# A change to a kernel

A Trainium2 kernel in raw Bass. Each change is traced through the code before it is run; then its result is given, and at the end why.

## The inputs

From the reference program:

~~~python
D_MODEL = 1024
BATCH = 1
SEQ = 256
DEPTH = 2
HEAD_DIM = 64
GRID_W = 64
Q_BLOCK = 128
EPS = 1e-6
NEG_BIG = -1e30
F_MIN = 1e-6
A_HEADS = 6
A_KV_HEADS = 2
ROPE_THETA = 10000.0
B_HEADS = 4
B_KEY_DIM = 64
B_CHUNK = 64
C_HEADS = 6
C_KV_HEADS = 2
C_BRANCHES = ((128, 1), (512, 4), (2048, 16))
D_FF = 2816
CONV_W = 3
A_W = A_HEADS * HEAD_DIM
B_W = B_HEADS * HEAD_DIM
B_K = B_HEADS * B_KEY_DIM
C_W = C_HEADS * HEAD_DIM
MIX_W = A_W + B_W + C_W
SPLITS = (A_W, A_KV_HEADS * HEAD_DIM, A_KV_HEADS * HEAD_DIM,
          B_K, B_K, B_K, B_W, B_W,
          C_W, C_KV_HEADS * HEAD_DIM, C_KV_HEADS * HEAD_DIM)
IN_W = sum(SPLITS)
CONV_CH = 512
CONV_K = 3
FOX_HEADS = 8
FOX_WIDTH = FOX_HEADS * HEAD_DIM
EVEN_IN = 3 * CONV_CH + 3 * FOX_WIDTH + FOX_HEADS
NSA_GROUPS = 4
NSA_HPG = 4
NSA_HEADS = NSA_GROUPS * NSA_HPG
NSA_WIDTH = NSA_HEADS * HEAD_DIM
NSA_KV = NSA_GROUPS * HEAD_DIM
CMP_LEN = 32
CMP_STRIDE = 16
SLC_LEN = 64
SLC_TOPN = 16
WINDOW = 512
SLC_QCHUNK = 16
def setup_inputs(seed=0):
    out = dict(first_inputs(seed))
    for name, value in second_inputs(seed + 1).items():
        if name != "x":
            out[name + "_2"] = value
    return out
def setup_inputs(seed=0):
    import zlib
    import numpy as np
    out = dict(_drawn_inputs(seed))
    spreads = {}
    factors = {'norm_g': 4.089,
     'a_q_norm': 8.0,
     'a_k_norm': 8.0,
     'b_out_norm': 8.0,
     'c_q_norm': 8.0,
     'c_k_norm': 8.0,
     'conv_b': 5.767,
     'ada_b_2': 5.015,
     'norm_g_2': 2.739,
     'even_q_g_2': 56.248,
     'even_k_g_2': 56.525,
     'odd_b_gate_2': 64.0,
     'odd_q_g_2': 47.817,
     'odd_k_g_2': 43.206,
     'odd_cmp_pos_2': 50.295,
     'rel_table_2': 26.28,
     'even_b_f_2': 30.912,
     'odd_cmp_w1_2': 3.312,
     'odd_cmp_w2_2': 2.738,
     'peer_w_q_2': 3.102,
     'peer_keys_2': 3.149,
     'peer_u_2': 3.807,
     'peer_v_2': 3.122}
    for name, (base, spread) in spreads.items():
        noise = np.random.default_rng([zlib.crc32(name.encode()), seed]).standard_normal(out[name].shape)
        drawn = base * np.exp(spread * noise) if base else spread * noise
        out[name] = jnp.asarray(drawn.astype(out[name].dtype))
    for name, factor in factors.items():
        out[name] = (out[name] * factor).astype(out[name].dtype)
    return out
~~~

## The kernel

This version passes the check below. Parts that the changes do not touch are left out, as marked.

~~~python
import math
from contextlib import ExitStack
import numpy as np
import concourse.bass as bass
from concourse import mybir
F32 = mybir.dt.float32
BF16 = mybir.dt.bfloat16
U32 = mybir.dt.uint32
ALU = mybir.AluOpType
ACT = mybir.ActivationFunctionType
AX = mybir.AxisListType
P = 128
D = 1024
T = 256
HD = 64
DC = D // P
TT = T // P
DEPTH = 2
# ... lines 19 to 22 left out
FC = FF // P
GRID_W = 64
SCALE = HD ** -0.5
UNIT = 1024
RING = 8
ADA_RING = 4
ADA = 6 * DC
N_CMP, CMP_LEN, CMP_STRIDE = 15, 32, 16
NSA_H, REL_BUCKETS, REL_MAX = 16, 32, 128
# ... lines 32 to 35 left out
PH, NK, TOPK = 8, 128, 16
U_IN, U_OUT, U_UP, U_DOWN = 22, DC, 2 * FC, FC
# ... lines 38 to 42 left out
B_PEER = (B_FOX + U_FOX + U_PQ, B_FOX + U_FOX + U_PQ + 2 * NK + U_NSA + U_PQ)
B_NSA = B_PEER[0] + 2 * NK
# ... lines 45 to 50 stand in the diff
        for name, k in (("ng1", DC), ("ng2", DC), ("cw0", 2 * FC), ("cw1", 2 * FC), ("cw2", 2 * FC), ("cb", 2 * FC),
                        ("aq", 1), ("ak", 1), ("cq", 1), ("ck_lo", 1), ("ck_hi", 1), ("bo", 1), ("lb", 4)):
# ... lines 53 to 60 left out
        at[name] = n
        n += k
    return at, n
# ... lines 64 to 71 stand in the diff
N_ALIBI, N_LM, N_CAUSAL = 6 * 384, 7 * P, 384
def constants():
# ... lines 74 to 79 left out
    rot = np.zeros((P, P))
# ... lines 81 to 127 left out
    one = np.zeros((REL_BUCKETS + 1, 2 * T), np.float32)
    for k in range(REL_BUCKETS):
        one[k] = (b == k) & (n >= 0)
    one[REL_BUCKETS] = n < 0
# ... lines 132 to 141 left out
def lay_out(x):
    A = np.asarray
# ... lines 144 to 187 left out
        at, cols = r * (REL_BUCKETS + 1), slice(r * NSA_H, (r + 1) * NSA_H)
# ... lines 189 to 205 left out
        rows = g["w_out"][l].reshape(16, HD, D)
# ... lines 207 to 239 left out
    rows = g["odd_w_out_2"][0].reshape(16, HD, D)
# ... lines 241 to 251 left out
    out["small"] = np.ascontiguousarray(np.concatenate([bd[0], bd[1], keys[0].reshape(P, -1), keys[1].reshape(P, -1)], 1))
    u = g["peer_u_2"].reshape(DEPTH, NK, NK, DC, P)
# ... lines 254 to 259 stand in the diff
    with ctx:
        sb = lambda name, shape, dt=F32: ctx.enter_context(nc.sbuf_tensor(name, shape, dt))
        sems = {}
        def sem(name):
            if name not in sems:
                sems[name] = ctx.enter_context(nc.semaphore(name))
            return sems[name]
# ... lines 267 to 273 stand in the diff
        std = sb("std", [P, T])
        rstd = sb("rstd", [P, T])
# ... lines 276 to 281 left out
        extra = sb("extra", [P, 2 * UNIT])
        arena = sb("arena", [P, 128 * T])
        top = [0]
        def place(*shape):
            n = int(np.prod(shape))
            v = arena[:, top[0]:top[0] + n]
            top[0] += n
            assert top[0] <= 128 * T, top[0]
            if len(shape) == 1:
                return v
            names = "abcde"[:len(shape)]
            return v.rearrange(f"p ({' '.join(names)}) -> p {' '.join(names)}", **dict(zip(names[1:], shape[1:])))
        const = lambda name: consts[:, CONST[name][0]:CONST[name][1]]
        ident, ones, blk, rot = const("ident"), const("ones"), const("blk"), const("rot")
        cos, sin, iota, half, lvl = const("cos"), const("sin"), const("iota"), const("half"), const("lvl")
        sel8 = const("sel8").rearrange("p (h m) -> p h m", h=8)
        cmask = const("cmask").rearrange("p (t n) -> p t n", t=TT)
# ... lines 299 to 314 left out
        after_levels, top[0] = top[0], levels
# ... lines 316 to 321 left out
        top[0] = after_levels
# ... lines 323 to 336 left out
        top[0] = mixers
# ... lines 338 to 340 left out
        top[0] = levels
        ada_first = [place(D) for _ in range(6)]
        top[0] = mixers
        ada_first += [place(D) for _ in range(10)]
        assert len(ada_first) == 16
        late_row = hT[:, 0:4].rearrange("p c t -> p (c t)")
        late_junk = hT[:, 4:8].rearrange("p c t -> p (c t)")
        ada_slot = lambda n: ada_first[n] if n < 16 else (ada[:, n % 4] if n % 4 < 2 else extra[:, (n % 2) * D:(n % 2 + 1) * D])
        top[0] = mixers
# ... lines 350 to 355 left out
        top[0] = mixers
# ... lines 357 to 362 left out
        top[0] = 0
        relc = place(2 * T + REL_W)
        bias = place(NSA_H, T)
# ... lines 366 to 372 left out
        kzc = place(2, 2, N_CMP)
        gates = place(TT, 48)
# ... lines 375 to 409 stand in the diff
        gate_banks = [[lev[k][:, :] for k in range(2)], [four[:, 1024 * k:1024 * (k + 1)] for k in range(2)]]
        S = lambda u: lev[0][:, 512 * (u % 2):512 * (u % 2) + 512].rearrange("p (h k) -> p h k", h=2)
# ... lines 412 to 414 left out
        def plan(name, n, first=0):
# ... lines 416 to 457 left out
        freed = lambda *j: (sem(f"freed{job[j] % 4}"), job[j] // 4 + 1)
# ... lines 459 to 476 left out
        def nsa_units():
            us = []
            for c in range(8):
                g2, j = c // 4, c % 4
                for t in range(TT):
                    for br in range(2):
                        at = (8 * g2 + j) * 3 + 1 + br
# ... lines 484 to 492 left out
        ADA_TURNS = [[24] + [2] * FC + [6] * 4, [0] + [2] * (FC - 4) + [0] * 8]
# ... lines 494 to 499 stand in the diff
            def seq(ins, signal=chain, value=None):
                if value is None:
                    n[signal] = n.get(signal, 0) + 1
                    ins.then_inc(sem(signal), 1)
                    eng.wait_ge(sem(signal), n[signal])
                else:
                    ins.then_inc(signal, 1)
                    eng.wait_ge(signal, value)
            return seq
        @ex.sync
        def _(sp):
# ... lines 511 to 523 left out
            def load_unit(src, u):
                if u >= RING:
                    sp.wait_ge(sem("units_used"), u - RING + 1)
                sp.dma_start(ring[:, u % RING].rearrange("p c n -> p (c n)"), src)\
                    .then_inc(sem(f"unit_in{u % RING}"), 16)
            load_ada(4)
            sp.dma_start(xT[:, :, :], io["xT_in"]).then_inc(sem("x_in"), 16)
            sp.dma_start(consts[:, 0:FIRST], io["consts"][:, 0:FIRST]).then_inc(sem("ones_in"), 16)
            load_ada(12)
            for l in range(DEPTH):
                turns = iter(ADA_TURNS[l][1:])
# ... lines 535 to 541 stand in the diff
                        sp.dma_start(crow[:, 1], io["c_rows"][:, 1]).then_inc(sem("c2_in"), 16)
                    if k == U_IN + 5:
                        load_ada(ADA_TURNS[l][0])
                    at = k - (U_IN + U_OUT)
# ... lines 546 to 551 left out
            def load_experts(p):
                late = io["ada"][3].rearrange("(g k) p n -> g k p n", k=RING)
                def groups_of(side, g0, g1, beside=False):
                    base = B_PEER[p] + side * NK
                    groups = io[("peer_u", "peer_v")[side]][p].rearrange("(g k) p n -> g k p n", k=RING)[g0:g1]
                    with sp.Fori(0, g1 - g0) as g:
                        for k in range(RING):
# ... lines 559 to 562 left out
                            if beside:
                                sp.wait_ge(sem("late_used"), g * RING + (k + 1))
                                sp.dma_start(extra[:, (k % 2) * D:(k % 2 + 1) * D].rearrange("p (o n) -> p o n", o=1),
                                             late[bass.ds(g, 1), k].rearrange("o p n -> p o n"))\
                                    .then_inc(sem(f"late_in{k % 2}"), 16)
                groups_of(0, 0, NG)
                if p:
# ... lines 570 to 576 stand in the diff
            sp.dma_start(w2bd[:, :, :].rearrange("p a m -> p (a m)"), io["small"][:, 0:2 * P]).then_inc(sem("w2_in"), 16)
# ... lines 578 to 583 left out
                    sp.wait_ge(sem("sums_y"), 1)
# ... lines 585 to 592 left out
        def _(pe):
# ... lines 594 to 703 left out
                    pe.wait_ge(sem("consts_in"), 16)
# ... lines 705 to 766 left out
            def scores_of_keys(p):
# ... lines 768 to 773 left out
                for k in range(8):
# ... lines 775 to 777 left out
                    for j in range(2):
                        h = 2 * (k % 4) + j
                        mm(b[:, j * T:(j + 1) * T], qP[:, h, (k // 4) * P:(k // 4 + 1) * P], keysb[:, :],
                           signal=filled("ps", p, k)[0] if j else None)
            def experts(p):
# ... lines 783 to 816 stand in the diff
                        mm_(lev[t][:, o * P:(o + 1) * P], chosen[:, t, o].rearrange("p h r -> p (h r)"), ident,
# ... lines 818 to 847 stand in the diff
                ins = nc.tensor.matmul(o, lhsT, rhs, start=True, stop=True)
                if signal is not None:
                    ins.then_inc(signal, 1)
# ... lines 851 to 974 left out
        def _(act):
            seq = counter(act, "act_chain")
            A = nc.scalar.activation
            def wait(*sv):
                act.wait_ge(*sv)
            def norm(o):
                A(tiny[:, :], epsc[:, :], ACT.Sqrt).then_inc(sem("act_free"), 1)
# ... lines 982 to 1042 left out
            def experts(p):
# ... lines 1044 to 1047 left out
                for k in range(8):
                    wait(*filled("ps", p, k))
                    A(sP[:, k // 4, 2 * (k % 4):2 * (k % 4) + 2], bank_of("ps", p, k)[:, :]
# ... lines 1051 to 1075 stand in the diff
            wait(sem("params_in"), 16)
# ... lines 1077 to 1083 left out
                    A(crow[:, 1], crow[:, 1], ACT.Silu).then_inc(sem("c_silu"), 1)
# ... lines 1085 to 1169 left out
                    A(v[:, :, hh, hh * HD:(hh + 1) * HD], src, ACT.Copy).then_inc(signal if hh and signal else sem("act_free"), 1)
# ... lines 1171 to 1280 left out
        def _(pool):
            G = nc.gpsimd
            seq = counter(pool, "pool_chain")
            def attention(name, us, u0):
                for k in range(len(us)):
# ... lines 1286 to 1289 left out
                    for hh in range(2):
                        ins = G.tensor_scalar(dg[:, u % 4, hh], ident, rinv[:, u % 4, hh:hh + 1], None, ALU.mult)
                        ins.then_inc(sem("diag_ready") if hh else sem("diag_half"), 1)
            pool.wait_ge(sem("consts_in"), 16)
            for l in range(DEPTH):
                for k in range(8):
                    pool.wait_ge(sem("decays"), (l * 8 + k + 1) * 4)
                    pool.wait_ge(sem("keys_ready"), l + 1)
                    G.tensor_tensor(ek[:, k % 2], ek[:, k % 2], fk, ALU.mult).then_inc(sem("keys_decayed"), 1)
                attention(("att", l), units_of(l), l * NATT)
                for k in range(FC):
                    g = l * FC + k
# ... lines 1302 to 1325 stand in the diff
            seq = counter(dve, "dve_chain")
            def wait(*sv):
                dve.wait_ge(*sv)
            ada_n = [0]
            def do_ada(k):
                for _ in range(min(k, EARLY - ada_n[0])):
# ... lines 1332 to 1336 left out
                    if n == DEPTH * ADA:
                        wait(sem("c_silu"), 2)
                    l, ch = n // ADA, n % ADA
                    seq(V.tensor_tensor_reduce(out=junk, in0=ada_slot(n), in1=crow[:, l // DEPTH], scale=1.0,
# ... lines 1341 to 1355 stand in the diff
                for w in range(2):
                    if a <= 3 * w + 1 < b:
                        g = col(f"ng{w + 1}", l, 0, DC) if l < DEPTH else col("png", None, ((l - DEPTH) * 2 + w) * DC, DC)
                        seq(V.tensor_scalar(gscale[:, l, w], mod[:, l, 3 * w + 1], 1.0, None, ALU.add))
                        seq(V.tensor_tensor(gscale[:, l, w], gscale[:, l, w], g, ALU.mult))
# ... lines 1361 to 1436 left out
            wait(sem("c_silu"), 1)
# ... lines 1438 to 1446 left out
                    wait(sem("consts_in"), 16)
# ... lines 1448 to 1488 left out
                        seq(V.tensor_tensor(r2, bank_of("rot", l, i)[:, :].rearrange("p (a t) -> p a t", a=2), bc(sin), ALU.mult),
                            freed("rot", l, i)[0], freed("rot", l, i)[1])
# ... lines 1491 to 1559 left out
            def k_norms(dst, raw, rs, lo, hi):
                for hh, g in enumerate((lo, hi)):
                    last = V.scalar_tensor_tensor(out=dst[:, :, hh], in0=raw, scalar=g, in1=rs, op0=ALU.mult, op1=ALU.mult)
# ... lines 1563 to 1610 stand in the diff
                seq(V.tensor_tensor(chT[:, 3], chT[:, 2], chT[:, 4], ALU.subtract))
                seq(V.tensor_copy(chT[:, 2], part_b))
                seq(V.tensor_copy(part_b, chT[:, 3]))
# ... lines 1614 to 1654 stand in the diff
                                           scalar=mod[:, 2 + p, 5, c:c + 1], in1=xT[:, c], op0=ALU.mult, op1=ALU.add)\
                        .then_inc(sem("x_ready" if c % 2 else "x_half"), 1)
                dve.wait_ge(sem("x_ready"), 4 * (6 + 2 * p))
            norm(4)
# ... lines 1659 to 1664 stand in the diff
            R8 = slice(0, 8)
# ... lines 1666 to 1752 left out
            dve.sem_inc(sem("vN_ready"), 1)
            attention(("attN",), nsa_units(), N0)
            residual(("nsaout",), 3, 2)
# ... lines 1756 to 1762 stand in the diff
    arrays = lay_out(inputs)
    nc = bacc.Bacc("TRN2", target_bir_lowering=False, num_devices=1)
    io = {n: nc.dram_tensor("in_" + n, arrays[n].shape, F32, kind="ExternalInput").ap() for n in INPUTS}
# ... lines 1766 to 1769 left out
~~~

## The check

Each version is built for the chip and then run in the instruction-level simulator with its race detector on. The run must end, and the outputs must be finite and agree with the reference within bounds. A version can fail by a data race, a semaphore race, a deadlock, NaN or inf, wrong values, a read of memory that it has not written, or a refusal by the build. The simulator fills memory that was never written with NaN and refuses most reads of bytes that still belong to an earlier tile.

## Change 1, to the kernel above

~~~diff
--- before.py
+++ after.py
@@ -45,6 +45,13 @@
 FOX_ORDER = (6, 7, 8, 9, 12, 0, 1, 2, 3, 4, 5, 10, 11)
 NSA_ORDER = (0, 1, 2, "w1", 3, 4, 5, 6, 7, 8, 10, 9)
 NG = NK // RING
+NS = 64
+ND = T - NS
+SLOTS = P // NS
+NR = PH * TOPK // SLOTS
+ROWS = 4
+GATES = ND // 4
+GPG = GATES // (NG // 2)
 def columns():
     at, n = {}, 0
     for l in range(DEPTH):
@@ -64,8 +71,8 @@
 COL, N_COL = columns()
 CONST = {}
 _n = 0
-for _name, _k in (("ident", P), ("ones", P), ("blk", P), ("rot", P), ("cos", T), ("sin", T), ("iota", P),
-                  ("half", 2), ("lvl", 8), ("sel8", 8 * P), ("cmask", 2 * N_CMP), ("vmask", 8)):
+for _name, _k in (("ident", P), ("ones", P), ("blk", P), ("iota", P), ("half", 2), ("lvl", 8),
+                  ("cmask", 2 * N_CMP), ("vmask", 8), ("rot", P), ("cos", T), ("sin", T), ("sel8", 8 * P)):
     CONST[_name] = (_n, _n + _k)
     _n += _k
 N_CONST = _n
@@ -254,6 +261,10 @@
     out["peer_u"] = np.ascontiguousarray(u.transpose(0, 2, 4, 3, 1)).reshape(DEPTH, NK, P, UNIT)
     v = g["peer_v_2"].reshape(DEPTH, NK, NK, D)
     out["peer_v"] = np.ascontiguousarray(v.transpose(0, 2, 1, 3))
+    rows = np.empty((DEPTH, NK, NK, 2, D), f32)
+    rows[:, :, :, 0] = g["peer_u_2"].reshape(DEPTH, NK, NK, D).transpose(0, 2, 1, 3)
+    rows[:, :, :, 1] = out["peer_v"]
+    out["peer_rows"] = rows.reshape(DEPTH * NK * NK, 2 * D)
     return out
 def build(nc, io, out):
     ctx = ExitStack()
@@ -267,7 +278,8 @@
         ring = sb("ring", [P, RING, DC, P])
         xT = sb("xT", [P, DC, T])
         hT = sb("hT", [P, DC, T])
-        consts = sb("consts", [P, N_CONST])
+        SPENT = CONST["rot"][0]
+        consts = sb("consts", [P, SPENT + 2 * D])
         params = sb("params", [P, N_COL])
         mod = sb("mod", [P, 2 * DEPTH, 6, DC])
         gscale = sb("gscale", [P, 2 * DEPTH, 2, DC])
@@ -375,35 +387,45 @@
         cmx, csm = place(TT, NSA_H), place(TT, NSA_H)
         vrep = place(2, P)
         assert top[0] <= common
-        acts = arena[:, :].rearrange("p (j t) -> p j t", t=T)
-        acts_g = arena[:, :].rearrange("p (g k t) -> p g k t", k=RING, t=T)
-        top[0] = NK // 2 * T
+        acts = arena[:, 0:NK * ND].rearrange("p (j t) -> p j t", t=ND)
+        acts_g = arena[:, 0:NK * ND].rearrange("p (g k t) -> p g k t", k=RING, t=ND)
+        rows = arena[:, NK * ND:NK * ND + ROWS * 2 * D].rearrange("p (b x) -> p b x", b=ROWS)
+        top[0] = NK // 2 * ND
         qP = place(PH, T)
+        cand = qP.rearrange("p h t -> p (h t)").rearrange("p (h a b) -> p h a b", h=PH, a=TOPK)
         sP = place(TT, PH, 2, NK)
         wk = place(T)
         sv = place(TT, PH, 2, TOPK)
         siu = place(TT, PH, 2, TOPK).bitcast(U32)
         sif = place(TT, PH, 2, TOPK)
-        cand = place(PH, TOPK, TOPK)
         cvv = place(TT, PH, TOPK)
         ciu = place(TT, PH, TOPK).bitcast(U32)
         cau = place(TT, 2, PH, TOPK).bitcast(U32)
         caf = place(TT, 2, PH, TOPK)
         hit = place(PH * TOPK, TOPK)
         chosen = place(TT, 3, PH, TOPK)
-        gsum = place(TT, PH)
-        chT = sb("chT", [P, 5, T])
+        assert top[0] <= NK * ND
+        gsum = sb("gsum", [P, TT, PH])
+        chT = sb("chT", [P, 5, ND])
         keysb = sb("keysb", [P, 2 * NK])
         w2bd = sb("w2bd", [P, 2, P])
-        turn = sb("turn", [P, 2, 4])
         zero = sb("zero", [P, P])
+        fold = sb("fold", [P, NS])
+        twice = sb("twice", [P, SLOTS * NS])
+        xn = consts[:, SPENT:SPENT + D]
+        ysum = consts[:, SPENT + D:SPENT + 2 * D]
+        eid = keysb[:, 0:NR].bitcast(U32)
+        row_gate = keysb[:, NR:2 * NR]
+        row_act = keysb[:, 2 * NR:3 * NR]
+        row_w = keysb[:, 3 * NR:4 * NR]
+        dist = [b[:, 0:2 * P].bitcast(BF16).rearrange("p (t x) -> p t x", t=4) for b in (std, rstd)]
         HALF = NK // 2
         PARTS = 3
         extra_b = extra[:, :].bitcast(BF16)
         hot_r = extra_b[:, 0:8 * P].rearrange("p (b t x) -> p b t x", b=2, t=4)
         hot_c = extra_b[:, 8 * P:8 * P + 8 * PARTS * HALF].rearrange("p (b t s x) -> p b t s x", b=2, t=4, s=PARTS)
-        part_b = extra_b[:, 3072:3072 + T]
-        gate_of = extra[:, 1664:1664 + 4 * HALF].rearrange("p (t j) -> p t j", t=4)
+        part_b = extra_b[:, 3072:3072 + ND]
+        gate_of = extra[:, 1536:1536 + 8 * HALF].rearrange("p (b j t) -> p b j t", b=2, t=4)
         lev = [ctx.enter_context(nc.psum_tensor(f"lev{i}", [P, 1024], F32)) for i in range(2)]
         four = ctx.enter_context(nc.psum_tensor("banks", [P, 2048], F32))
         banks = [four[:, 512 * i:512 * (i + 1)] for i in range(4)]
@@ -494,6 +516,10 @@
         EARLY = 3 * ADA
         FIRST = CONST["ones"][1]
         LATE = NG - ADA // RING
+        EARLY_ROWS = 24
+        dots = lambda n: min(NR, 1 + n // 2) if n else 0
+        sums_by = lambda n: n - dots(n)
+        row_steps = lambda step: EARLY_ROWS + step - step // 3
         ex = ctx.enter_context(nc.Block())
         def counter(eng, chain):
             n = {}
@@ -535,7 +561,7 @@
                 for k in range(U_LAYER):
                     load_unit(io["stream_first"][l * U_LAYER + k], l * U_LAYER + k)
                     if l == 0 and k == 1:
-                        sp.dma_start(consts[:, FIRST:], io["consts"][:, FIRST:]).then_inc(sem("consts_in"), 16)
+                        sp.dma_start(consts[:, FIRST:N_CONST], io["consts"][:, FIRST:]).then_inc(sem("consts_in"), 16)
                     if l == 0 and k == RING - 1:
                         sp.dma_start(mixc, io["mixer_consts"]).then_inc(sem("mixc_in"), 16)
                     if l == 0 and k == RING:
@@ -570,7 +596,7 @@
                     groups_of(1, 0, NG)
                 else:
                     groups_of(1, 0, LATE)
-                    sp.wait_ge(sem("gates_used"), 2 * (T // 4) + 2)
+                    sp.wait_ge(sem("gates_used"), 2 * GATES)
                     sp.dma_start(late_row, io["c_rows"][:, 1]).then_inc(sem("late_row_in"), 16)
                     groups_of(1, LATE, NG, True)
             sp.dma_start(keysb[:, :], io["small"][:, 2 * P:4 * P]).then_inc(sem("keys_in"), 16)
@@ -783,34 +809,42 @@
                 base = B_PEER[p]
                 for k in range(4):
                     pe.wait_ge(*freed("ps", p, 4 + k))
+                for i in range(SLOTS):
+                    for c in range(DC):
+                        mm_(lev[0][i * NS:(i + 1) * NS, c * P:(c + 1) * P], hT[:, c, 0:NS], ident,
+                            sem("xn_filled") if i == SLOTS - 1 and c == DC - 1 else None)
                 def gates_of(half, g, k):
-                    q = (2 * p + half) * (T // 4) + k
-                    g8 = (g - (NG // 2 if half == 0 else 0)) * RING
-                    pe.wait_ge(sem("hot_rows"), g8 + (q + 1))
-                    pe.wait_ge(sem("hot_cols"), g8 + (q + 1))
-                    pe.wait_ge(sem("gates_used"), g8 + (q + 1))
+                    q = (2 * p + half) * GATES + k
+                    pe.wait_ge(sem("hot_rows"), g * GPG + (q + 1))
+                    pe.wait_ge(sem("hot_cols"), g * GPG + (q + 1))
+                    pe.wait_ge(sem("gates_summed"), g * GPG + (q + 1))
                     for t in range(4):
                         ins = nc.tensor.matmul(gate_banks[half][k % 2][:, t * 256:t * 256 + PARTS * HALF],
                                                hot_r[:, k % 2, t], hot_c[:, k % 2, t].rearrange("p s x -> p (s x)"),
                                                start=True, stop=True)
                     ins.then_inc(sem("gates_filled"), 1)
                 def inputs(g0, g1, gates):
-                    with pe.Fori(g0, g1) as g:
+                    with pe.Fori(0, g1 - g0) as g:
                         for k in range(RING):
-                            u = base + k
-                            if gates:
+                            u = base + g0 * RING + k
+                            if gates and k < GPG:
                                 gates_of(0, g, k)
                             pe.wait_ge(sem(f"unit_in{u % RING}"), g * 16 + 16 * (u // RING + 1))
                             if k % 2 == 0:
-                                pe.wait_ge(sem("act_freed"), g * 4 + (p * 4 * NG + k // 2 + 1))
+                                pe.wait_ge(sem("act_freed"), g * 4 + ((p * NG + g0) * 4 + k // 2 + 1))
                             for c in range(DC):
-                                ins = nc.tensor.matmul(banks[k // 2][:, (k % 2) * T:(k % 2 + 1) * T],
-                                                       ring[:, u % RING, c], hT[:, c], start=c == 0, stop=c == DC - 1)
+                                ins = nc.tensor.matmul(banks[k // 2][:, (k % 2) * ND:(k % 2 + 1) * ND],
+                                                       ring[:, u % RING, c], hT[:, c, NS:T], start=c == 0, stop=c == DC - 1)
                                 if c == 0:
                                     ins.then_inc(sem("units_used"), 1)
                                 if c == DC - 1 and k % 2:
                                     ins.then_inc(sem("act_filled"), 1)
-                inputs(0, NG // 2, False)
+                inputs(0, 4, False)
+                pe.wait_ge(sem("chosen"), p * TT + 1)
+                mm_(lev[1][:, 0:3 * P], twice[:, :], chosen[:, 0].rearrange("p o h r -> p (o h r)"), sem("rows_chosen"))
+                inputs(4, NG // 2, False)
+                pe.wait_ge(sem("xn_ready"), 2 * (p + 1))
+                pe.wait_ge(sem("eid_ready"), p + 1)
                 for t in range(TT):
                     pe.wait_ge(sem("chosen"), p * TT + t + 1)
                     for o in range(3):
@@ -818,30 +852,33 @@
                             sem("chosen_filled") if o == 2 else None)
                 pe.wait_ge(sem("chosen_T"), (p + 1) * TT)
                 inputs(NG // 2, NG, True)
-                pe.wait_ge(sem("gates_used"), (2 * p + 1) * (T // 4) + 2)
+                pe.wait_ge(sem("gates_used"), (2 * p + 1) * GATES)
                 pe.wait_ge(sem("act_freed"), (p + 1) * 4 * NG + 4)
                 for b in range(4):
                     nc.tensor.matmul(lev[b // 2][:, (b % 2) * 512:(b % 2 + 1) * 512], zero[:, :], consts[:, 0:512],
                                      start=True, stop=True)
                 base2 = B_PEER[p] + NK
                 def outputs(g0, g1, gates):
-                    with pe.Fori(g0, g1) as g:
+                    with pe.Fori(0, g1 - g0) as g:
                         for k in range(RING):
-                            u = base2 + k
-                            if gates:
+                            u = base2 + g0 * RING + k
+                            if gates and k < GPG:
                                 gates_of(1, g, k)
                             pe.wait_ge(sem(f"unit_in{u % RING}"), g * 16 + 16 * (u // RING + 1))
                             for c in range(DC):
-                                ins = nc.tensor.matmul(lev[c // 4][:, (c % 4) * T:(c % 4 + 1) * T], ring[:, u % RING, c],
-                                                       acts_g[:, bass.ds(g, 1), k], start=False, stop=True,
+                                ins = nc.tensor.matmul(lev[c // 4][:, (c % 4) * T + NS:(c % 4 + 1) * T], ring[:, u % RING, c],
+                                                       acts_g[:, g0:g1][:, bass.ds(g, 1), k], start=False, stop=True,
                                                        skip_group_check=True)
                                 if c == 0:
                                     ins.then_inc(sem("units_used"), 1)
                 outputs(0, NG // 2, True)
-                pe.wait_ge(sem("gates_used"), (2 * p + 2) * (T // 4) + 2)
+                pe.wait_ge(sem("gates_used"), (2 * p + 2) * GATES)
                 outputs(NG // 2, NG, False)
-                nc.tensor.matmul(lev[1][:, 512:1024], zero[:, :], consts[:, 0:512], start=False, stop=True,
-                                 skip_group_check=True).then_inc(sem("sums_y"), 1)
+                pe.wait_ge(sem("rows_used"), (p + 1) * NR)
+                for c in range(DC):
+                    ins = nc.tensor.matmul(lev[c // 4][:, (c % 4) * T:(c % 4) * T + NS], ysum[:, c * P:(c + 1) * P], fold[:, :],
+                                           start=False, stop=True, skip_group_check=True)
+                ins.then_inc(sem("sums_y"), 1)
                 state["unit"] += 2 * NK
                 state["pending"] = False
             def mm_(o, lhsT, rhs, signal=None):
@@ -1051,25 +1088,70 @@
                       .rearrange("p (h s k) -> p h s k", h=2, s=2), ACT.Copy).then_inc(freed("ps", p, k)[0], 1)
                 if p == 0:
                     act.sem_inc(sem("act_freed"), 4)
+                wait(sem("xn_filled"), p + 1)
+                for i in range(2):
+                    A(xn[:, 512 * i:512 * (i + 1)], lev[0][:, 512 * i:512 * (i + 1)], ACT.Copy).then_inc(sem("xn_ready"), 1)
                 def gelu(g0, g1):
                     with act.Fori(g0, g1) as g:
                         for k in range(4):
                             act.wait_ge(sem("act_filled"), g * 4 + (p * 4 * NG + k + 1))
-                            A(acts_g[:, bass.ds(g, 1), 2 * k:2 * k + 2], banks[k][:, :]
+                            A(acts_g[:, bass.ds(g, 1), 2 * k:2 * k + 2], banks[k][:, 0:2 * ND]
                               .rearrange("p (o a t) -> p o a t", o=1, a=2), ACT.Gelu_apprx_tanh).then_inc(sem("act_freed"), 1)
-                gelu(0, NG // 2 - 2)
-                for t in range(TT):
+                def gelu_of(g, k):
+                    act.wait_ge(sem("act_filled"), (p * NG + g) * 4 + k + 1)
+                    A(acts_g[:, g, 2 * k:2 * k + 2], banks[k][:, 0:2 * ND].rearrange("p (a t) -> p a t", a=2),
+                      ACT.Gelu_apprx_tanh).then_inc(sem("act_freed"), 1)
+                def exp_of(t):
                     wait(sem("gate_diff"), p * TT + t + 1)
                     A(chosen[:, t, 2], chosen[:, t, 2], ACT.Exp).then_inc(sem("gate_exp"), 1)
-                gelu(NG // 2 - 2, NG // 2)
+                def weights(k0, k1):
+                    for k in range(k0, k1):
+                        wait(sem("dotted"), p * NR + k + 1)
+                        A(row_act[:, k:k + 1], row_act[:, k:k + 1], ACT.Gelu_apprx_tanh).then_inc(sem("row_gelu"), 1)
+                        wait(sem("row_gelu"), p * NR + k + 1)
+                        A(row_w[:, k:k + 1], row_act[:, k:k + 1], ACT.Copy, scale=row_gate[:, k:k + 1]).then_inc(sem("weighted"), 1)
+                def hot_rows_of(step):
+                    n = 2 * p * GATES + step
+                    q = step % GATES
+                    if n >= 2:
+                        wait(sem("gates_filled"), n - 1)
+                    for t in range(4):
+                        A(dist[q % 2][:, t], iota, ACT.Abs, bias=chT[:, 0, 4 * q + t:4 * q + t + 1])\
+                            .then_inc(sem("row_dist" if t == 3 else "act_free"), 1)
+                    wait(sem("row_dist"), n + 1)
+                    A(hot_r[:, q % 2], dist[q % 2], ACT.Relu, bias=ones[:, 0:1], scale=-1.0).then_inc(sem("hot_rows"), 1)
+                gelu(0, 2)
+                exp_of(0)
+                gelu(2, 6)
+                exp_of(1)
+                early = dots(EARLY_ROWS)
+                for j in range(8):
+                    gelu_of(6 + j // 4, j % 4)
+                    weights(j * early // 8, (j + 1) * early // 8)
                 for t in range(TT):
                     wait(sem("chosen_filled"), p * TT + t + 1)
-                    A(chT[:, 0:3, t * P:(t + 1) * P], lev[t][:, 0:3 * P].rearrange("p (o q) -> p o q", o=3), ACT.Copy)\
-                        .then_inc(sem("chosen_T"), 1)
-                gelu(NG // 2, NG)
+                    of, at = (slice(NS, P), slice(0, P - NS)) if t == 0 else (slice(0, P), slice(P - NS, ND))
+                    src = lev[t][:, 0:3 * P].rearrange("p (o q) -> p o q", o=3)
+                    A(chT[:, 0, at], src[:, 0, of], ACT.Copy, scale=-1.0).then_inc(sem("act_free"), 1)
+                    A(chT[:, 1:3, at], src[:, 1:3, of], ACT.Copy).then_inc(sem("chosen_T"), 1)
+                wait(sem("chosen_T"), (p + 1) * TT)
+                hot_rows_of(0)
+                hot_rows_of(1)
+                for step in range(2 * GATES):
+                    if step + 2 < 2 * GATES:
+                        hot_rows_of(step + 2)
+                    if step < GATES:
+                        g, k = step // GPG, step % GPG
+                        for j in range(k * 4 // GPG, (k + 1) * 4 // GPG):
+                            gelu_of(NG // 2 + g, j)
+                    if step:
+                        weights(dots(row_steps(step - 1)), dots(row_steps(step)))
+                after = row_steps(2 * GATES)
+                weights(dots(row_steps(2 * GATES - 1)), dots(after + 16))
                 if p == 0:
                     wait(sem("late_row_in"), 16)
                     A(late_row, late_row, ACT.Silu).then_inc(sem("c_silu"), 1)
+                weights(dots(after + 16), NR)
             wait(sem("eps_set"), 1)
             wait(sem("c_in"), 16)
             seq(A(crow[:, 0], crow[:, 0], ACT.Silu), "c_silu")
@@ -1302,24 +1384,18 @@
                     pool.wait_ge(sem("a_silu"), g + 1)
                     G.tensor_tensor(zT[:, k], sa[:, g % 2], cv[:, g % 4, 1], ALU.mult).then_inc(sem("z_ready"), 1)
             attention(("attF",), fox_units(), F0)
-            def hot_rows(p):
-                pool.wait_ge(sem("chosen_T"), (p + 1) * TT)
-                rows = chT[:, 0].rearrange("p (g k t) -> p g k t", k=2, t=4)
-                for half in range(2):
-                    q = (2 * p + half) * (T // 4)
-                    with pool.Fori(0, T // 8) as g:
-                        for k in range(2):
-                            pool.wait_ge(sem("gates_used"), g * 2 + (q + k + 1))
-                            pool.sem_inc(sem("pool_step"), 1)
-                            G.tensor_copy(turn[:, k:k + 1], rows[:, bass.ds(g, 1), k]).then_inc(sem("turn"), 1)
-                            pool.wait_ge(sem("turn"), g * 2 + (q + k + 1))
-                            pool.sem_inc(sem("pool_step"), 1)
-                            for t in range(4):
-                                ins = G.tensor_scalar(hot_r[:, k, t], iota, turn[:, k, t:t + 1], None, ALU.is_equal)
-                            ins.then_inc(sem("hot_rows"), 1)
-            hot_rows(0)
+            def fetch_rows(p):
+                pool.wait_ge(sem("eid_ready"), p + 1)
+                for k in range(NR):
+                    n = p * NR + k
+                    if n >= ROWS:
+                        pool.wait_ge(sem("rows_used"), n - ROWS + 1)
+                    G.indirect_dma_start(out=rows[:, k % ROWS], out_offset=None, in_=io["peer_rows"],
+                                         in_offset=bass.IndirectOffsetOnAxis(ap=eid[:, k:k + 1], axis=0))\
+                        .then_inc(sem(f"rows_in{k % ROWS}"), 16)
+            fetch_rows(0)
             attention(("attN",), nsa_units(), N0)
-            hot_rows(1)
+            fetch_rows(1)
         @ex.vector
         def _(dve):
             V = nc.vector
@@ -1341,15 +1417,11 @@
                                                scalar=0.0, op0=ALU.mult, op1=ALU.add,
                                                accum_out=mod[:, l, ch // DC, ch % DC:ch % DC + 1]), "ada_used")
                     ada_n[0] += 1
-            def late_ada():
-                dve.sem_inc(sem("late_used"), 2)
-                wait(sem("c_silu"), 3)
-                for n in range(ADA):
-                    wait(sem(f"late_in{n % 2}"), 16 * (n // 2 + 1))
-                    seq(V.tensor_tensor_reduce(out=late_junk, in0=extra[:, (n % 2) * D:(n % 2 + 1) * D], in1=late_row,
-                                               scale=1.0, scalar=0.0, op0=ALU.mult, op1=ALU.add,
-                                               accum_out=mod[:, 3, n // DC, n % DC:n % DC + 1]), sem("late_used"), n + 3)
-                mods(3, 0, 6)
+            def late_ada(n):
+                wait(sem(f"late_in{n % 2}"), 16 * (n // 2 + 1))
+                seq(V.tensor_tensor_reduce(out=late_junk, in0=extra[:, (n % 2) * D:(n % 2 + 1) * D], in1=late_row,
+                                           scale=1.0, scalar=0.0, op0=ALU.mult, op1=ALU.add,
+                                           accum_out=mod[:, 3, n // DC, n % DC:n % DC + 1]), sem("late_used"), n + 3)
             def mods(l, a, b):
                 m = mod[:, l, a:b]
                 seq(V.tensor_tensor(m, m, col("bada", l, a * DC, (b - a) * DC).rearrange("p (a c) -> p a c", c=DC), ALU.add))
@@ -1563,48 +1635,74 @@
                     if hh == 0:
                         seq(last)
                 return last
-            def choose(p):
-                for t in range(TT):
-                    wait(*freed("ps", p, 4 * t + 3))
-                    for h in range(PH):
-                        for s in range(2):
-                            x, v, i = sP[:, t, h, s], sv[:, t, h, s], siu[:, t, h, s]
-                            seq(V.max(v[:, 0:8], x))
-                            seq(V.max_index(i[:, 0:8], v[:, 0:8], x))
-                            seq(V.match_replace(wk[:, 0:NK], v[:, 0:8], x, -3e38))
-                            seq(V.max(v[:, 8:16], wk[:, 0:NK]))
-                            seq(V.max_index(i[:, 8:16], v[:, 8:16], wk[:, 0:NK]))
-                    flat = lambda a: a.rearrange("p h s r -> p (h s r)")
-                    seq(V.tensor_copy(flat(sif[:, t]), flat(siu[:, t])))
-                    seq(V.tensor_tensor(cand, sv[:, t, :, 0].unsqueeze(3).broadcast_to([P, PH, TOPK, TOPK]),
-                                        sv[:, t, :, 1].unsqueeze(2).broadcast_to([P, PH, TOPK, TOPK]), ALU.add))
-                    for h in range(PH):
-                        x, v, i = cand[:, h].rearrange("p a b -> p (a b)"), cvv[:, t, h], ciu[:, t, h]
+            def choose(p, t):
+                wait(*freed("ps", p, 4 * t + 3))
+                for h in range(PH):
+                    for s in range(2):
+                        x, v, i = sP[:, t, h, s], sv[:, t, h, s], siu[:, t, h, s]
                         seq(V.max(v[:, 0:8], x))
                         seq(V.max_index(i[:, 0:8], v[:, 0:8], x))
-                        seq(V.match_replace(wk, v[:, 0:8], x, -3e38))
-                        seq(V.max(v[:, 8:16], wk))
-                        seq(V.max_index(i[:, 8:16], v[:, 8:16], wk))
-                    g = chosen[:, t, 2]
-                    seq(V.tensor_tensor(g, cvv[:, t], cvv[:, t, :, 0:1].broadcast_to([P, PH, TOPK]), ALU.subtract), "gate_diff")
-                    seq(V.tensor_scalar(cau[:, t, 0], ciu[:, t], 4, None, ALU.logical_shift_right))
-                    seq(V.tensor_scalar(cau[:, t, 1], ciu[:, t], 15, None, ALU.bitwise_and))
-                    seq(V.tensor_copy(caf[:, t], cau[:, t]))
-                    for s in range(2):
-                        at = caf[:, t, s].rearrange("p h r -> p (h r)").unsqueeze(2).broadcast_to([P, PH * TOPK, TOPK])
-                        io16 = iota[:, 0:TOPK].unsqueeze(1).broadcast_to([P, PH * TOPK, TOPK])
-                        seq(V.tensor_tensor(hit, io16, at, ALU.is_equal))
-                        h4 = hit.rearrange("p (h r) a -> p h r a", h=PH)
-                        seq(V.tensor_tensor(h4, h4, sif[:, t, :, s].unsqueeze(2).broadcast_to([P, PH, TOPK, TOPK]), ALU.mult))
-                        seq(V.tensor_reduce(chosen[:, t, s].rearrange("p h r -> p (h r)"), hit, AX.X, ALU.add))
-                for t in range(TT):
-                    g = chosen[:, t, 2]
-                    wait(sem("gate_exp"), p * TT + t + 1)
-                    seq(V.tensor_reduce(gsum[:, t], g, AX.X, ALU.add))
-                    seq(V.reciprocal(gsum[:, t], gsum[:, t]))
-                    seq(V.tensor_tensor(g, g, gsum[:, t].unsqueeze(2).broadcast_to([P, PH, TOPK]), ALU.mult), "chosen")
+                        seq(V.match_replace(wk[:, 0:NK], v[:, 0:8], x, -3e38))
+                        seq(V.max(v[:, 8:16], wk[:, 0:NK]))
+                        seq(V.max_index(i[:, 8:16], v[:, 8:16], wk[:, 0:NK]))
+                flat = lambda a: a.rearrange("p h s r -> p (h s r)")
+                seq(V.tensor_copy(flat(sif[:, t]), flat(siu[:, t])))
+                if t == 1:
+                    expert_rows(p)
+                seq(V.tensor_tensor(cand, sv[:, t, :, 0].unsqueeze(3).broadcast_to([P, PH, TOPK, TOPK]),
+                                    sv[:, t, :, 1].unsqueeze(2).broadcast_to([P, PH, TOPK, TOPK]), ALU.add))
+                for h in range(PH):
+                    x, v, i = cand[:, h].rearrange("p a b -> p (a b)"), cvv[:, t, h], ciu[:, t, h]
+                    seq(V.max(v[:, 0:8], x))
+                    seq(V.max_index(i[:, 0:8], v[:, 0:8], x))
+                    seq(V.match_replace(wk, v[:, 0:8], x, -3e38))
+                    seq(V.max(v[:, 8:16], wk))
+                    seq(V.max_index(i[:, 8:16], v[:, 8:16], wk))
+                g = chosen[:, t, 2]
+                seq(V.tensor_tensor(g, cvv[:, t], cvv[:, t, :, 0:1].broadcast_to([P, PH, TOPK]), ALU.subtract), "gate_diff")
+                seq(V.tensor_scalar(cau[:, t, 0], ciu[:, t], 4, None, ALU.logical_shift_right))
+                seq(V.tensor_scalar(cau[:, t, 1], ciu[:, t], 15, None, ALU.bitwise_and))
+                seq(V.tensor_copy(caf[:, t], cau[:, t]))
+                for s in range(2):
+                    at = caf[:, t, s].rearrange("p h r -> p (h r)").unsqueeze(2).broadcast_to([P, PH * TOPK, TOPK])
+                    io16 = iota[:, 0:TOPK].unsqueeze(1).broadcast_to([P, PH * TOPK, TOPK])
+                    seq(V.tensor_tensor(hit, io16, at, ALU.is_equal))
+                    h4 = hit.rearrange("p (h r) a -> p h r a", h=PH)
+                    seq(V.tensor_tensor(h4, h4, sif[:, t, :, s].unsqueeze(2).broadcast_to([P, PH, TOPK, TOPK]), ALU.mult))
+                    seq(V.tensor_reduce(chosen[:, t, s].rearrange("p h r -> p (h r)"), hit, AX.X, ALU.add))
+                wait(sem("gate_exp"), p * TT + t + 1)
+                seq(V.tensor_reduce(gsum[:, t], g, AX.X, ALU.add))
+                seq(V.reciprocal(gsum[:, t], gsum[:, t]))
+                seq(V.tensor_tensor(g, g, gsum[:, t].unsqueeze(2).broadcast_to([P, PH, TOPK]), ALU.mult), "chosen")
+            def expert_rows(p):
+                wait(sem("rows_chosen"), p + 1)
+                for i in range(SLOTS):
+                    R, C = slice(i * NS, (i + 1) * NS), i * NR
+                    seq(V.scalar_tensor_tensor(out=row_w[R], in0=lev[1][R, P + C:P + C + NR], scalar=float(NK),
+                                               in1=lev[1][R, C:C + NR], op0=ALU.mult, op1=ALU.add))
+                    seq(V.tensor_copy(row_gate[R], lev[1][R, 2 * P + C:2 * P + C + NR]))
+                seq(V.tensor_scalar(eid, row_w, float(p * NK * NK), None, ALU.add), "eid_ready")
+            def row_ops(p, n0, n1):
+                for n in range(n0, n1):
+                    if dots(n + 1) > dots(n):
+                        k = dots(n)
+                        wait(sem(f"rows_in{k % ROWS}"), 16 * ((p * NR + k) // ROWS + 1))
+                        u = rows[:, k % ROWS, 0:D]
+                        V.tensor_tensor_reduce(out=u, in0=u, in1=xn, scale=1.0, scalar=0.0, op0=ALU.mult, op1=ALU.add,
+                                               accum_out=row_act[:, k:k + 1]).then_inc(sem("dotted"), 1)
+                    else:
+                        k = sums_by(n)
+                        wait(sem("weighted"), p * NR + k + 1)
+                        if p * NR + k:
+                            wait(sem("rows_used"), p * NR + k)
+                        V.scalar_tensor_tensor(out=ysum, in0=rows[:, k % ROWS, D:2 * D], scalar=row_w[:, k:k + 1], in1=ysum,
+                                               op0=ALU.mult, op1=ALU.add).then_inc(sem("rows_used"), 1)
             def experts(p):
-                choose(p)
+                seq(V.memset(ysum, 0.0))
+                choose(p, 0)
+                choose(p, 1)
+                wait(sem("xn_ready"), 2 * (p + 1))
+                row_ops(p, 0, EARLY_ROWS)
                 wait(sem("chosen_T"), (p + 1) * TT)
                 seq(V.tensor_copy(part_b, chT[:, 2]))
                 seq(V.tensor_copy(chT[:, 4], part_b))
@@ -1614,41 +1712,51 @@
                 seq(V.tensor_copy(chT[:, 4], part_b))
                 seq(V.tensor_tensor(chT[:, 3], chT[:, 3], chT[:, 4], ALU.subtract))
                 if p == 0:
-                    dve.sem_inc(sem("gates_used"), 2)
-                odd = chT[:, :, 0:T - 8].rearrange("p o (g k t) -> p o g k t", k=2, t=4)
-                even = chT[:, :, 8:T].rearrange("p o (g k t) -> p o g k t", k=2, t=4)
-                for half in range(2):
-                    q = (2 * p + half) * (T // 4)
-                    by_token = arena[:, half * HALF * T:(half + 1) * HALF * T]\
-                        .rearrange("p (j g k t) -> p g k t j", j=HALF, k=2, t=4)
-                    def columns_of(k, of):
-                        for t in range(4):
-                            ins = V.scalar_tensor_tensor(
-                                out=hot_c[:, k, t], in0=iota[:, half * HALF:(half + 1) * HALF].unsqueeze(1).broadcast_to([P, PARTS, HALF]),
-                                scalar=of(1, 2, t), in1=of(2, 5, t).broadcast_to([P, PARTS, HALF]),
-                                op0=ALU.is_equal, op1=ALU.mult)
-                        ins.then_inc(sem("hot_cols"), 1)
-                    def weigh(k, dst, turn_no):
-                        dve.wait_ge(sem("gates_used"), turn_no + 1)
-                        dve.wait_ge(sem("gates_filled"), turn_no)
-                        V.tensor_reduce(gate_of, gate_banks[half][k].rearrange("p (t x) -> p t x", t=4)[:, :, 0:PARTS * HALF]
-                                        .rearrange("p t (s j) -> p t j s", s=PARTS), AX.X, ALU.add).then_inc(sem("gates_summed"), 1)
-                        dve.wait_ge(sem("gates_summed"), turn_no)
-                        V.tensor_tensor(dst, gate_of.unsqueeze(1), dst, ALU.mult).then_inc(sem("gates_used"), 1)
-                    wait(sem("act_freed"), 4 + p * 4 * NG + (half + 1) * 2 * NG)
-                    columns_of(0, lambda a, b, t: chT[:, a:b, t:t + 1] if b - a > 1 else chT[:, a, t:t + 1])
-                    with dve.Fori(0, T // 8 - 1) as g:
-                        dve.wait_ge(sem("gates_used"), g * 2 + (q + 2))
-                        columns_of(1, lambda a, b, t: odd[:, a:b, bass.ds(g, 1), 1, t] if b - a > 1 else odd[:, a, bass.ds(g, 1), 1, t])
-                        weigh(0, by_token[:, bass.ds(g, 1), 0], g * 2 + (q + 1))
-                        dve.wait_ge(sem("gates_used"), g * 2 + (q + 3))
-                        columns_of(0, lambda a, b, t: even[:, a:b, bass.ds(g, 1), 0, t] if b - a > 1 else even[:, a, bass.ds(g, 1), 0, t])
-                        weigh(1, by_token[:, bass.ds(g, 1), 1], g * 2 + (q + 2))
-                    columns_of(1, lambda a, b, t: chT[:, a:b, T - 4 + t:T - 3 + t] if b - a > 1 else chT[:, a, T - 4 + t:T - 3 + t])
-                    weigh(0, by_token[:, T // 8 - 1:T // 8, 0], q + T // 4 - 1)
-                    weigh(1, by_token[:, T // 8 - 1:T // 8, 1], q + T // 4)
+                    dve.sem_inc(sem("gates_summed"), 2)
+                def columns_of(step):
+                    n = 2 * p * GATES + step
+                    half, q = step // GATES, step % GATES
+                    if n >= 2:
+                        wait(sem("gates_filled"), n - 1)
+                    for t in range(4):
+                        at = 4 * q + t
+                        ins = V.scalar_tensor_tensor(
+                            out=hot_c[:, q % 2, t], in0=iota[:, half * HALF:(half + 1) * HALF].unsqueeze(1).broadcast_to([P, PARTS, HALF]),
+                            scalar=chT[:, 1, at:at + 1], in1=chT[:, 2:5, at:at + 1].broadcast_to([P, PARTS, HALF]),
+                            op0=ALU.is_equal, op1=ALU.mult)
+                    ins.then_inc(sem("hot_cols"), 1)
+                def weigh(step):
+                    n = 2 * p * GATES + step
+                    half, q = step // GATES, step % GATES
+                    dst = acts[:, half * HALF:(half + 1) * HALF, 4 * q:4 * q + 4]
+                    wait(sem("gates_filled"), n + 1)
+                    if n >= 2:
+                        wait(sem("gates_used"), n - 1)
+                    V.tensor_reduce(gate_of[:, q % 2], gate_banks[half][q % 2].rearrange("p (t x) -> p t x", t=4)[:, :, 0:PARTS * HALF]
+                                    .rearrange("p t (s j) -> p j t s", s=PARTS), AX.X, ALU.add).then_inc(sem("gates_summed"), 1)
+                    wait(sem("gates_summed"), n + 3)
+                    V.tensor_tensor(dst, gate_of[:, q % 2], dst, ALU.mult).then_inc(sem("gates_used"), 1)
+                columns_of(0)
+                for step in range(2 * GATES):
+                    if step % GATES == 0:
+                        wait(sem("act_freed"), 4 + p * 4 * NG + (step // GATES + 1) * 2 * NG)
+                    if step + 1 < 2 * GATES:
+                        columns_of(step + 1)
+                    weigh(step)
+                    row_ops(p, row_steps(step), row_steps(step + 1))
+                at = row_steps(2 * GATES)
+                row_ops(p, at, at + 16)
+                at += 16
                 if p == 0:
-                    late_ada()
+                    dve.sem_inc(sem("late_used"), 2)
+                    wait(sem("c_silu"), 3)
+                    for n in range(ADA):
+                        late_ada(n)
+                        m = at + (n + 1) // 2
+                        row_ops(p, min(at + n // 2, 2 * NR), min(m, 2 * NR))
+                    mods(3, 0, 6)
+                else:
+                    row_ops(p, at, 2 * NR)
                 wait(sem("sums_y"), p + 1)
                 for c in range(DC):
                     V.scalar_tensor_tensor(out=xT[:, c], in0=lev[c // 4][:, (c % 4) * T:(c % 4 + 1) * T],
@@ -1659,6 +1767,9 @@
             seq(V.memset(fzero, 0.0))
             seq(V.memset(cum, 0.0))
             seq(V.memset(zero[:, :], 0.0))
+            for i in range(SLOTS):
+                seq(V.tensor_copy(twice[:, i * NS:(i + 1) * NS], ident[:, 0:NS]))
+            seq(V.tensor_tensor(fold[:, :], ident[:, 0:NS], ident[:, NS:2 * NS], ALU.add))
             seq(V.memset(vF, 0.0), "vF_zero")
             pair = lambda b: b[:, :].rearrange("p (a t) -> p a t", a=2)
             wait(*filled("fin", 12))
@@ -1756,7 +1867,7 @@
             norm(7)
             experts(1)
 INPUTS = ("xT_in", "params", "consts", "mixer_consts", "rel", "c_rows", "ada", "small",
-          "stream_first", "stream_fox", "stream_nsa", "peer_u", "peer_v")
+          "stream_first", "stream_fox", "stream_nsa", "peer_u", "peer_v", "peer_rows")
 def kernel(**inputs):
     from concourse import bacc
     from concourse.bass_utils import run_bass_kernel_spmd
~~~

### Trace

1. The hunks in order.
 - Constants: NS=64, ND=192, SLOTS=2, NR=64, ROWS=4, GATES=48, GPG=6.
 - `CONST` is reordered so that `rot`, `cos`, `sin`, `sel8` come last.
 - A new DRAM input `peer_rows` is [32768, 2048].
 - `consts` grows to SPENT+2048 columns; `xn` and `ysum` lie over the spent constants.
 - Arena: `acts` shrinks, a `rows` ring appears, `cand` becomes a view of `qP`, and `eid`, `row_gate`, `row_act`, `row_w` become views of `keysb`.
 - `dist` lies over `std` and `rstd`; `gate_of` has two buffers.
 - SP: the end of the `consts` load and one `gates_used` wait change.
 - PE: transposes into `lev[0]`, a `twice` matmul into `lev[1]`, Fori from 0, and a `fold` matmul.
 - ACT: takes over `hot_rows`, and gains `weights` and `gelu_of`.
 - Pool: `fetch_rows` with indirect DMAs replaces `hot_rows`.
 - DVE: `choose` runs per t, with `expert_rows`, `row_ops`, and unrolled `columns_of`/`weigh`; setup fills `twice` and `fold`.

2. Arena space, in floats. `acts` takes 128·192 = 24576 and `rows` 8192, which ends at 32768 = 128·T. Scratch starts at 12288: qP to 14336, sP 18432, wk 18688, sv 19200, siu 19712, sif 20224, cvv 20480, ciu 20736, cau 21248, caf 21760, hit 23808, chosen 24576. The assert holds with equality. SBUF growth: consts +384, chT −320, turn −8, gsum +16, fold +64, twice +128 floats, about 1 KiB. The total cannot be formed.

3. Constants. SPENT = 4·128+2+8+30+8 = 560 and N_CONST = 560+1664 = 2224, so `consts` has 2608 columns. FIRST is still 256. The load `FIRST:N_CONST` matches its source. `consts[:, 0:512]`, used with `zero`, stays below SPENT. The readers of `sel8` and the fill in `constants()` are left out.

4. `cand` over `qP`. The new line is `cand = qP.rearrange("p h t -> p (h t)")...`: 8·16·16 = 2048 floats, exactly all of `qP`. Who still reads `qP` when DVE writes `cand` for t=0? PE in `scores_of_keys` reads `qP[:, h, (k // 4) * P:(k // 4 + 1) * P]` for k=0..7; k=4..7 read columns 128:256 of every head. DVE enters `choose(p, 0)` with `wait(*freed("ps", p, 4 * t + 3))`, that is job k=3. ACT raises that after its copy of bank k=3, which follows PE's fill of k=3. That orders DVE after the reads of k=0..3 only.

5. Can another edge cover k=4..7? Between that wait and `seq(V.tensor_tensor(cand, ...))`, every DVE op is a `seq` on DVE's own chain: 16·5 max/replace ops and the `sif` copy. None waits on PE or ACT. `if t == 1: expert_rows(p)` brings a PE wait only in the second call. The `wait(*freed("ps", p, 7))` comes with t=1, after the t=0 `cand` write. The `memset` of `ysum` waits on DVE alone. Elapsed time on DVE is long, but time is no order: the engines are independent processors that synchronise only through semaphores, as the Trainium skill's Architecture page states. So the DVE write and PE's reads for k=4..7 have no ordering path. In the old code `cand` had its own `place`, so the same early wait was harmless. This stands as a race.

6. `expert_rows`: `in0=lev[1][R, P + C:...]` and `in1=lev[1][R, C:...]` are both PSUM tensors in one VectorE instruction. The Trainium skill's PSUM page says that VectorE takes at most one tensor input from PSUM and that trn2 reads the second as zeros with no error. `eid` would then lose its first-key part and fetch wrong rows. Whether the build refuses this or the simulator reproduces it, the printed lines do not show. It is a second fault, met later, at t=1. The index formula itself, second·128 + first + p·16384, matches `transpose(0, 2, 1, 3)`.

7. `keysb` views. DVE writes `row_w` after `rows_chosen`, which PE raises after its score matmuls; matmuls complete in program order. Closed by `wait(sem("rows_chosen"), p + 1)`.

8. Row ring. dots(1)=1, dots(2)=2, dots(3)=2: n=0 and n=1 are dots, n=2 is sum 0, then they alternate. n=125 is dot 63, n=126 sum 62, n=127 sum 63. Fetch k waits for `rows_used` k−3; dot k follows sum k−2, so no stall. The wait `rows_in{k % 4}` at 16·((64p+k)//4+1) is the full count for its slot, with one DMA in flight per semaphore.

9. Early exchange. PE runs `inputs(0,4)` and then waits for `chosen` 1. ACT does `gelu(0,2)`, then `exp_of(0)`, which DVE needs for that; `gelu(2,6)` then finds groups 4 and 5 after the `twice` matmul. DVE reaches `gate_diff` for t=1 and ACT answers. ACT's `weights` up to dots(24)=13 covers DVE's 11 sums. No cycle.

10. Gate steps. PE's step n waits for `gates_summed` n+1: 2 initial plus n−1 earlier sums, so the buffer of n−2 is clear. DVE waits n+3 = 2+(n+1) before multiplying. Middle trip, step 8 (g=1, k=2): `gelu_of(9, 1)` needs units 2 and 3, hence gate step 9. ACT has issued `hot_rows_of(10)`, DVE issues `columns_of(9)` before `weigh(8)`, so it moves. At step 48 DVE waits for `act_freed` 4+64p+64; ACT's last gelu stands at step 47 before its `weights`. At step 95 no further columns are issued.

11. Tail. row_steps(96) = 24+96−32 = 88; 16 more gives 104, and 48 late_ada turns add 24, giving 128 = 2·NR. ACT's silu of `late_row` comes after dots(104)=53 weights, all dotted by DVE before `wait(sem("c_silu"), 3)`. PE's `rows_used` wait is then met.

12. Other overlays. `part_b` (float 1536..1632) lies under `gate_of`, but its last read is a `seq` op before `weigh`. `dist` slot reuse is behind `gates_filled` n−1, which implies the Relu of n−2. PE transposes chosen into `lev` only after `xn_ready` and `eid_ready`. These close.

13. Weighing. The first fault met is the t=0 write of `cand` over `qP`, while PE's score matmuls k=4..7 have no semaphore path to it; it is unordered on every schedule. The two-PSUM operand of `expert_rows` comes after it and depends on how the tools treat it. The semaphore counts hold, so deadlock is unlikely. The forecast is a data race on the bytes shared by `qP` and `cand`.

Verdict before the run: it fails with a data race (chance of passing: 27 in 100).

### Result

The version was refused by the build.

~~~text
AssertionError: scalar_tensor_tensor: in0 and in1 cannot both be in PSUM; an instruction reads at most one non-scalar input from PSUM (copy one to SBUF first)
  line 1807, in _: experts(0)
  line 1703, in experts: choose(p, 1)
  line 1651, in choose: expert_rows(p)
  line 1681, in expert_rows: seq(V.scalar_tensor_tensor(out=row_w[R], in0=lev[1][R, P + C:P + C + NR], scalar=float(NK),
~~~

## Trying a fix

Step 6 found this: at line 1681, reached from `choose(p, 1)`, `in0` and `in1` are both slices of `lev[1]`, in PSUM. One must reach SBUF first; `row_w[R]` can hold it. Step 4's `cand` race would show next, so the t=0 write gets its missing wait too.

~~~diff
--- before.py
+++ after.py
@@ -1648,5 +1648,7 @@
                 flat = lambda a: a.rearrange("p h s r -> p (h s r)")
                 seq(V.tensor_copy(flat(sif[:, t]), flat(siu[:, t])))
-                if t == 1:
+                if t == 0:
+                    wait(*freed("ps", p, 7))
+                else:
                     expert_rows(p)
                 seq(V.tensor_tensor(cand, sv[:, t, :, 0].unsqueeze(3).broadcast_to([P, PH, TOPK, TOPK]),
@@ -1679,6 +1681,7 @@
                 for i in range(SLOTS):
                     R, C = slice(i * NS, (i + 1) * NS), i * NR
+                    seq(V.tensor_copy(row_w[R], lev[1][R, C:C + NR]))
                     seq(V.scalar_tensor_tensor(out=row_w[R], in0=lev[1][R, P + C:P + C + NR], scalar=float(NK),
-                                               in1=lev[1][R, C:C + NR], op0=ALU.mult, op1=ALU.add))
+                                               in1=row_w[R], op0=ALU.mult, op1=ALU.add))
                     seq(V.tensor_copy(row_gate[R], lev[1][R, 2 * P + C:2 * P + C + NR]))
                 seq(V.tensor_scalar(eid, row_w, float(p * NK * NK), None, ALU.add), "eid_ready")
~~~

The copy leaves one PSUM input, and `seq` orders it before the in-place multiply and add. ACT raises `freed("ps", p, 7)` after PE's last score matmul, and neither needs `cand`, so the wait closes the overlay without a cycle. No space is added. The risks are overlays whose other readers stand in left-out lines, chiefly `xn` and `ysum` over the constants, and any further build refusal that this one hid. Passing is about even. Chance of passing: 54 in 100.

The patched version passed the check.

The run confirms that the build accepts the split instruction and that the whole patched version passes in the simulator; it was not run on a chip. No run held the mended operand without the new wait, so "would show next" is not shown. The patch removes the fault itself: each VectorE instruction of `expert_rows` now takes at most one tensor input from PSUM. It gives up any overlap of the t=0 `cand` work with the last score matmuls. Copying the second-key slice instead would also serve.

## Why change 1 failed

The deciding rule is the limit of one non-scalar PSUM input to a VectorE instruction; the message states it, and the Trainium skill's PSUM page gives it too. `lev` comes from `nc.psum_tensor`. Nothing protected these lines before: `expert_rows` is new with the change. The first trip, i=0, already breaks the rule, so the build stops before any semaphore count or race is examined.

On a chip. The build refuses this version, so no program exists and nothing reaches a chip.

The trace in hindsight. Step 6 quoted the right line and the right limit, then left open whether the build would refuse it. Step 13 ranked it behind the race because t=1 comes later on the queue than t=0. That order holds only between faults met in a run. An operand that breaks an instruction rule can be refused when the instruction is constructed, before anything runs. The two `lev[1]` slices and the declaration of `lev` with `nc.psum_tensor` were printed, so the illegal operand pair was certain from the code, and the check lists a refusal by the build as a failure.

The race of steps 4 and 5 was never reached by a run. Its reasoning agrees with the code: `wait(*freed("ps", p, 4 * t + 3))` at t=0 covers only jobs 0 to 3, while `cand` lies over all of `qP`. The patched version does not have it, because it waits for `freed("ps", p, 7)` before the t=0 `cand` write. Its pass does not show that the wait was needed.

To carry over. When a change adds a two-tensor VectorE instruction fed from matmul results, check where each tensor input was allocated. Two in PSUM break the operand rule, and an operand the build refuses ranks ahead of any race, wherever it stands in the queue.
